# A change to a kernel

A Trainium2 kernel in raw Bass. Each change is traced through the code before it is run; then its result is given, and at the end why.

## The inputs

From the reference program:

~~~python
D_MODEL = 1024
BATCH = 1
SEQ = 1024
DEPTH = 1
GRID_W = 64
CTX_LEN = 256
N_MOD = 6
D_MIX = D_MODEL
D_REC = D_MIX // 2
REC_HEADS = 8
REC_HEAD_DIM = D_REC // REC_HEADS
CONV_W = 4
LRU_C = 8.0
D_POOL = D_MIX // 4
POOL_WINDOWS = (2, 4, 8, 16)
POOL_GROUP = D_POOL // len(POOL_WINDOWS)
D_FOUR = D_MIX - D_REC - D_POOL
FOUR_HEADS = 4
FOUR_HEAD_DIM = D_FOUR // FOUR_HEADS
D_IN = 2 * D_REC + D_POOL + D_FOUR
N_GROUPS = 4
EXPERTS_PER_GROUP = 4
N_EXPERTS = N_GROUPS * EXPERTS_PER_GROUP
TOP_K_EXPERT = 2
D_EXPERT = 512
EPS = 1e-6
kernel_name = 'hybrid_rglru_pool_fourier_hmoe_dit'
~~~

The reference program's inputs, by name, type and shape:

~~~text
x: float32 [1, 1024, 1024]
c: float32 [1, 1024]
ctx: float32 [1, 256, 1024]
c_ctx: float32 [1024]
mod_w: float32 [1, 1024, 6144]
mod_b: float32 [1, 6144]
norm_mix_g: float32 [1, 1024]
norm_ffn_g: float32 [1, 1024]
w_in: float32 [1, 1024, 1536]
conv_w: float32 [1, 4, 512]
conv_b: float32 [1, 512]
rec_gate_a_w: float32 [1, 2, 8, 64, 64]
rec_gate_a_b: float32 [1, 2, 512]
rec_gate_x_w: float32 [1, 2, 8, 64, 64]
rec_gate_x_b: float32 [1, 2, 512]
rec_lambda: float32 [1, 2, 512]
pool_w: float32 [1, 4, 64, 64]
pool_scale: float32 [1, 256]
fourier_w: float32 [1, 4, 64, 64]
w_out: float32 [1, 1024, 1024]
router_group_w: float32 [1, 1024, 4]
router_group_b: float32 [1, 4]
router_expert_w: float32 [1, 1024, 16]
router_expert_b: float32 [1, 16]
expert_w_gate: float32 [1, 16, 1024, 512]
expert_w_up: float32 [1, 16, 1024, 512]
expert_w_down: float32 [1, 16, 512, 1024]
final_norm_g: float32 [1024]
~~~

## The kernel

This version passes the check below. Parts that the changes do not touch are left out, as marked.

~~~python
from contextlib import ExitStack
import numpy as np
import concourse.bass as bass
from concourse import mybir
F32 = mybir.dt.float32
F32R = mybir.dt.float32r
BF16 = mybir.dt.bfloat16
I32 = mybir.dt.int32
ALU = mybir.AluOpType
ACT = mybir.ActivationFunctionType
AX = mybir.AxisListType
P = 128
D = 1024
KD = D // P
SEQ = 1024
NT = SEQ // P
CTX = 256
NC_ = CTX // P
ROWS, COLS = 16, 64
D_REC, D_POOL, D_FOUR = 512, 256, 256
D_IN = 2 * D_REC + D_POOL + D_FOUR
NI = D_REC // P
TOT = CTX + SEQ
HALF = 512
# ... lines 25 to 32 left out
NS = MAXT + 3
CO = {}
# ... lines 35 to 48 left out
def constants():
# ... lines 50 to 79 left out
    q = HALF // 2
    even, odd = np.arange(0, HALF, 2), np.arange(1, HALF, 2)
    dft = np.zeros((HALF + 1, HALF))
    dft[0:q] = np.concatenate([np.cos(turn(even, np.arange(q + 1))), np.sin(turn(even, np.arange(1, q)))], axis=1)
    dft[q:HALF] = np.concatenate([np.cos(turn(odd, np.arange(q))), np.sin(turn(odd, np.arange(1, q + 1)))], axis=1)
    dft[HALF, 0:q + 1] = 1.0 - 2.0 * (np.arange(q + 1) % 2)
    return c, dft.astype(np.float32)
def build(nc, x, c, ctx, c_ctx, mod_w, mod_b, norm_mix_g, norm_ffn_g, w_in, conv_w, conv_b, gate_a_w, gate_a_b,
          gate_x_w, gate_x_b, lam, pool_w, pool_scale, fourier_w, w_out, rg_w, rg_b, re_w, re_b, wg, wu, wd,
          final_g, consts, dft, out):
# ... lines 90 to 93 left out
    with es:
# ... lines 95 to 97 left out
        def at(name, shape, dt, off):
            size = int(np.prod(shape[1:])) * (2 if dt == BF16 else 4)
            assert base + off + size <= end, (name, base + off + size - end)
            free_at[0] = max(free_at[0], off + size)
            return nc.alloc_sbuf_tensor_at(name, list(shape), dt, offset=base + off)
        cursor = [0]
        def keep(name, shape, dt=F32):
            off = cursor[0]
            size = int(np.prod(shape[1:])) * (2 if dt == BF16 else 4)
            cursor[0] += (size + 31) // 32 * 32
            return at(name, shape, dt, off)
        def sem(name):
            return es.enter_context(nc.semaphore(name))
        bank = [es.enter_context(nc.psum_tensor(f"bank{i}", [P, HALF], F32)) for i in range(8)]
# ... lines 112 to 117 stand in the diff
        sh_mix = keep("sh_mix", [P, KD, 2])
        silu_c = keep("silu_c", [P, 2, KD])
        rw = keep("rw", [P, KD, NG + NE])
# ... lines 121 to 127 left out
        PHASE = cursor[0]
        def K(name):
            return cst[:, CO[name][0]:CO[name][1]]
        ident, ones = K("ident"), K("ones")
        def V(name, i=None):
            a, b = PV[name]
            return pv[:, a:b] if i is None else pv[:, a + i:a + i + 1]
# ... lines 135 to 148 stand in the diff
        y_hi = at("y_hi", [P, NT, KD, P], F32R, rec0 + 32768)
        w_lo = at("w_lo", [P, KD, D], F32R, PHASE)
        y_lo = at("y_lo", [P, NT, KD, P], F32R, PHASE + 32768)
# ... lines 152 to 155 left out
        U = [at(f"U{d}", [P, TOT], F32, o + 5120 * d) for d in range(2)]; o += 10240
        ZPL = TOT + 6
        zpad = at("zpad", [P, ZPL], F32, o)
# ... lines 159 to 164 stand in the diff
        C1 = at("C1", [P, ROWS, COLS + 16], F32, o + 8192)
        zfold = [at(f"zfold{m}", [P, 2, 2, 256], F32, o + 2016 + 4096 * m) for m in range(2)]
        Vf = at("Vf", [P, 2, 4, 2, P], F32, o + 2016 + 8192); o += 16384
        ctxt = at("ctxt", [P, NC_, D], F32, rec0 + 35840)
        dtab = at("dtab", [P, 4, HALF], F32, rec0 + 4096)
        mwide = [mring[:, q].rearrange("p k n -> p (k n)").rearrange("p (a n) -> p a n", n=D) for q in range(2)]
        mfirst = mwide + [at(f"mfirst{n}", [P, 2, D], F32, PHASE + 8192 * (n - 2))[:] for n in range(2, 6)] + \
# ... lines 172 to 175 left out
        dalt = at("dalt", [1, HALF], F32, rec0 + 14336)
        bdg = at("bdg", [P, 4, NI, P], F32, o); o += 8192
# ... lines 178 to 180 left out
        wfb = at("wfb", [P, 2, P], F32, o); o += 1024
        csw = [cst[:, CO["cos64"][0]:CO["sin64"][1]], wfb[:].rearrange("p m n -> p (m n)")]
        wpb = at("wpb", [P, 2, P], F32, o)
        vmid = at("vmid", [1, 2, P], F32, o); o += 1024
        lamw = at("lamw", [P, 6, 2 * NI], F32, o); o += 192
        hb_ = at("hb_", [P, 4, NI], F32, o); o += 64
# ... lines 187 to 195 left out
        o = PHASE
        Y0, H0 = PHASE + 32768, rec0 + 32768
        raw_gu = [at(f"raw_gu{j}", [P, 2 * D], F32, (Y0, H0)[j % 2] + 24576 * (j // 2)) for j in range(KE)]
        GU = [(Y0 + 8192, H0 + 8192), (Y0 + 16384, H0 + 16384), (PHASE, PHASE + 8192), (PHASE + 16384, PHASE + 24576)]
        gu = [[at(f"gu{j}_{n}", [P, 2 * D], F32R, GU[j][n]) for n in range(2)] for j in range(KE)]
        dn = [[at(f"dn{j}_{n}", [P, D], F32R, PHASE + 73728 + 8192 * j + 4096 * n) for n in range(2)] for j in range(KE)]
# ... lines 202 to 205 left out
        ysc = at("ysc", [P, 2, D], F32, PHASE + 65536)
        oh = at("oh", [P, 2 * NT, P], BF16, PHASE + 65536)
        oh0 = at("oh0", [P, NT, P], BF16, PHASE + 65536 + 4096)
        o = H0 + 32768 + 8544
        sg = at("sg", [P, HALF], F32, o); o += 2048
# ... lines 211 to 250 left out
        s_prow = sem("constants_and_parameters_in")
        s_x = [sem(f"x_in{n}") for n in range(3)]
# ... lines 253 to 259 left out
        s_mod = [sem(f"modw_in{n}") for n in range(4)]
        s_modu = sem("first_modw_used")
        s_modp = sem("late_modw_used_by_pe")
        s_win = [sem(f"win_in{n}") for n in range(3)]
# ... lines 264 to 270 left out
        s_sph, s_spl, s_scr = sem("split_hi"), sem("split_lo"), sem("ffn_scale_ready")
# ... lines 272 to 281 left out
        s_z = sem("z_ready")
# ... lines 283 to 291 left out
        s_gth = sem("gelu_tanh")
        s_gel = sem("gelu_ready")
        s_pd = sem("pool_diff")
# ... lines 295 to 305 left out
        s_mst = sem("mod_row_stored")
# ... lines 307 to 363 left out
        s_tpv = sem("h_ready_vector")
# ... lines 365 to 370 left out
        s_fm = sem("final_mean")
        s_fr = sem("final_root")
        s_fo = sem("final_row")
# ... lines 374 to 380 stand in the diff
        UNITS = [(ct, part) for part in (0, 1) for ct in COLT[0:2]]
        UNITS += [(ct, part) for ct in COLT[2:] for part in ((("c",) if ct[0] == "x" else ()) + (0, 1))]
        UNIT = {u: n for n, u in enumerate(UNITS)}
        GPARTS = [(CTX, HALF), (CTX + HALF, HALF), (0, CTX)]
        GUNITS = [(i, d, g, q) for i in range(NI) for d in range(2) for g in range(2) for q in range(3)]
        NMC = 6 * D // 256
        MORD = (0, 1, 2, 5, 3, 4)
        mod_fill = lambda n: 2 + (n - 2 * MCH) // 2 + 1
        XPARTS = (range(0, 4), range(4, 8), range(8, 10))
        def turned(n):
            return bank[n if n < KD else 4 + n % 4][:, 0:HALF if n < 2 * KD else CTX]
        MCH = D // 256
# ... lines 393 to 396 left out
        def _(sp):
            xv = x[0].rearrange("(t p) d -> p t d", p=P)
            mv = mod_w[0].rearrange("(k p) n -> p k n", p=P)
            def load_mod(n):
                if n < 2 * MCH + 2:
                    sp.wait_ge(s_modu, 4)
                else:
# ... lines 404 to 420 stand in the diff
            sp.dma_start(ctxt[:], ctx[0].rearrange("(t p) d -> p t d", p=P)).then_inc(s_x[2], 16)
            sp.wait_ge(s_z0, 4)
            for d in range(2):
# ... lines 424 to 427 left out
            for h in range(2):
                sp.dma_start(wfb[64 * h:64 * h + 64, :, 64 * h:64 * h + 64],
# ... lines 430 to 436 left out
            everywhere = lambda a: a.partition_broadcast(P).rearrange("p a n -> p (a n)")
            def store_row(i):
# ... lines 439 to 461 stand in the diff
            sp.dma_start(dalt[:], dft[HALF:HALF + 1]).then_inc(s_dalt, 16)
            sp.dma_start(dtab[:], dft[0:HALF].rearrange("(k p) n -> p k n", p=P)).then_inc(s_dft, 16)
            sp.dma_start(xr[0][:], xv[:, 0]).then_inc(s_xr[0], 16)
            for h in range(2):
# ... lines 466 to 471 stand in the diff
            x1v = x1_d[0:SEQ].rearrange("(t p) d -> p t d", p=P)
            xnv = xn_d.rearrange("(t p) d -> p t d", p=P)
            def load_gate_up(e, j):
                for g, w in enumerate((wg, wu)):
                    sp.dma_start(raw_gu[j][:, g * D:(g + 1) * D].rearrange("p (k n) -> p k n", n=HALF),
# ... lines 477 to 480 left out
            for t in range(NT):
# ... lines 482 to 491 left out
                if t + NX < NT:
                    sp.wait_ge(s_x1d[t % NX], 16 * (t // NX + 1))
                    sp.wait_ge(s_t2, 2 * t + 2)
                    sp.dma_start(xr[t % NX][:], xv[:, t + NX]).then_inc(s_xr[t % NX], 16)
# ... lines 496 to 538 left out
        def _(pool):
# ... lines 540 to 542 left out
            pool.memset(wfb[:], 0.0).then_inc(s_z0, 1)
            pool.memset(wpb[:], 0.0).then_inc(s_z0, 1)
            pool.wait_ge(s_prow, 16 * (len(PV) + 1))
            pool.tensor_copy(tri_b[:], K("tri")).then_inc(s_tri, 1)
            pool.tensor_copy(ones_b[:], ones).then_inc(s_tri, 1)
            pool.tensor_copy(tokb[:, 0:2 * NT], K("tok128")).then_inc(s_tri, 1)
            pool.tensor_copy(tokb[:, 2 * NT:], K("tokp")).then_inc(s_tri, 1)
            chain = [0]
            def link(ins):
                chain[0] += 1
                ins.then_inc(s_pc, 1)
# ... lines 554 to 556 left out
            for m in range(2):
                z = yT[:, :, 4 + m, :]
                pool.wait_ge(s_zu, UNIT[(("p", m), 1)] + 1)
                if m == 1:
                    pool.wait_ge(s_pd, 1)
# ... lines 562 to 587 left out
                pool.tensor_tensor(z4, C0[:, :, 0:COLS].rearrange("p (t r) c -> p t r c", r=2), z4,
                                   ALU.subtract).then_inc(s_pd, 1)
# ... lines 590 to 649 left out
        def _(pe):
            pe.wait_ge(s_prow, 16 * (len(PV) + 1))
            pe.transpose(bank[7][:, 0:NPV], prow[0:NPV, :], ident[0:NPV, 0:NPV]).then_inc(s_pvp, 1)
            pe.wait_ge(s_silu, 1)
            def first_mod(n):
                m, q = n // MCH, n % MCH
                pe.wait_ge(s_mod[n // 2], 32)
                for kk in range(2):
                    k = 2 * q + kk
                    for c4 in range(4):
                        mm = pe.matmul(bank[6 + m][32 * c4:32 * c4 + 32, 0:256],
                                       silu_q[:, k].rearrange("p r g -> p (r g)"),
                                       mfirst[n][:, kk, 256 * c4:256 * c4 + 256], start=k == 0, stop=k == KD - 1)
                mm.then_inc(s_modu, 1)
            def turn_in(n):
                if KD - 2 <= n < KD:
                    pe.wait_ge(s_scsh, 1)
                if n >= KD:
                    pe.wait_ge(s_tpa if n % 2 == 0 else s_tpv, (n - 4) // 2 + 1)
                part, k = n // KD, n % KD
                for t in range(4 if part < 2 else NC_):
                    src = xt[:, 4 * part + t] if part < 2 else ctxt[:, t]
                    mm = pe.transpose(turned(n)[:, t * P:(t + 1) * P], src[:, k * P:(k + 1) * P], ident)
                mm.then_inc(s_tpe, 1)
            def mod_columns(m):
                pe.wait_ge(s_mcol, m + 1)
                for j in range(2):
                    mm = pe.matmul(bank[6][:, 256 + 8 * (2 * m + j):256 + 8 * (2 * m + j + 1)],
# ... lines 678 to 689 stand in the diff
            def z_unit(n, part, steps=range(KD)):
                ct = COLT[n]
                u = UNIT[(ct, part)]
                if 0 in steps:
# ... lines 694 to 704 stand in the diff
                    mm.then_inc(s_z, 1)
            def z_tile(n):
                for part in ((("c",) if COLT[n][0] == "x" else ()) + (0, 1)):
                    z_unit(n, part)
            turn_in(KD - 2)
            turn_in(KD - 1)
            z_unit(0, 0)
            z_unit(1, 0, range(0, 4))
# ... lines 713 to 715 left out
            z_unit(1, 0, range(4, KD))
            for n in range(KD + 4, 2 * KD):
                turn_in(n)
            z_unit(0, 1)
# ... lines 720 to 722 left out
            z_unit(1, 1, range(0, 4))
            for n in range(2 * KD + 4, 3 * KD):
                turn_in(n)
            z_unit(1, 1, range(4, KD))
            pe.wait_ge(s_tpa, 3 * KD // 2)
            pe.wait_ge(s_tpv, 3 * KD // 2)
            pe.wait_ge(s_bd, 16 * 12)
# ... lines 730 to 736 stand in the diff
                if d == 0:
                    pe.wait_ge(s_conv, i + 1)
                for g in range(2):
                    for q, (a, w) in enumerate(GPARTS):
                        n = GUNITS.index((i, d, g, q))
                        if n >= 3:
# ... lines 743 to 761 stand in the diff
                            mm = pe.matmul(bank[7][32 * c4:32 * c4 + 1, h * P:(h + 1) * P], ident[0:NPV, r:r + 1],
                                           prow[0:NPV, :], start=False, stop=h == 1)
                    mm.then_inc(s_mprod, 1)
            def pool_products():
                pe.wait_ge(s_pd, 2)
# ... lines 767 to 777 left out
            def middle_row(m):
                pe.wait_ge(s_zu, UNIT[(("f", m), 1)] + 1)
                pe.matmul(bank[5][0:1, m * P:(m + 1) * P], (zf0, zf1)[m][:, HALF:HALF + 1], csw[m][:, 0:P], start=True,
                          stop=True).then_inc(s_vm, 1)
            def feature_product(m):
                pe.wait_ge(s_fold, m + 1)
                for j in range(2):
                    u = NU + 2 * m + j
                    pe.wait_ge(s_zu, u - 3)
                    for i in range(2):
                        for g in range(2):
                            a = (2 * i + g) * P
                            mm = pe.matmul(bank[u % 4][:, a:a + P], zfold[m][:, g, j, i * P:(i + 1) * P],
                                           csw[m][:, g * P:(g + 1) * P], start=True, stop=True)
                    mm.then_inc(s_z, 1)
            def token_transform(m):
# ... lines 794 to 798 left out
                    b, w = FB[m][i // 2], 257 - i // 2
                    pe.matmul(b[:, 0:w], Vf[:, m, i, 0], dtab[:, i, 0:w], start=i % 2 == 0, stop=False)
                    pe.matmul(b[:, w:], Vf[:, m, i, 1], dtab[:, i, w:], start=False, stop=i == 3)
# ... lines 802 to 817 stand in the diff
                else:
                    z_unit(10, 0, range(0, 4))
                gates(i, 1)
            z_unit(10, 0, range(4, KD))
            z_unit(10, 1)
            pool_products()
            middle_row(0)
            z_tile(11)
            feature_product(0)
            pe.wait_ge(s_scr, 1)
# ... lines 828 to 840 left out
            def out_half(t, h, steps=range(KD)):
# ... lines 842 to 846 left out
                for k in steps:
                    if u == 0:
                        pe.wait_ge(s_spl, 1 + max(SPLIT.index(("w", k)), SPLIT.index(("y", k))))
                    cols, b = slice(h * HALF, (h + 1) * HALF), bank[(u + 2) % 4]
# ... lines 851 to 863 left out
            def logits(t, h):
# ... lines 865 to 867 left out
                for c4 in range(4):
                    mm = pe.matmul(bank[6][32 * c4:32 * c4 + 32, 0:P], rw2[:, 4 * h + c4, :], h2[:, 4 * h + c4, :],
# ... lines 870 to 872 left out
            def logit_sum(t):
# ... lines 874 to 876 left out
                pe.matmul(bank[7][:, 0:NG + NE], lgq[:], K("four"), start=True, stop=True).then_inc(s_lgp, 1)
# ... lines 878 to 938 left out
            def gate_up(E, par, j):
# ... lines 940 to 942 left out
                for g, kk in order:
                    k, a = 2 * j + kk, g * D + kk * HALF
                    w_hi, w_lo = gu[j][0][:, a:a + HALF], gu[j][1][:, a:a + HALF]
# ... lines 946 to 957 left out
            def down(s, E, j):
# ... lines 959 to 962 left out
                for h in range(2):
                    w_hi = dn[j][0][:, h * HALF:(h + 1) * HALF]
                    w_lo = dn[j][1][:, h * HALF:(h + 1) * HALF]
# ... lines 966 to 997 left out
            for j in range(KE):
                down(W - 1, NE - 1, j)
# ... lines 1000 to 1006 stand in the diff
                     ("convw", conv_w[0].rearrange("k (i q) -> (k i) q", q=P)), ("convb", rows(conv_b[0])),
# ... lines 1008 to 1017 stand in the diff
            A_(lamw[:, 1], lamw[:, 0], ACT.Exp, scale=-1.0).then_inc(s_lame, 1)
            def squares(b):
                act.wait_ge(s_x[b], 16)
                for t in XPARTS[b]:
                    src = xt[:, t] if t < NT else ctxt[:, t - NT]
                    if t >= 2:
                        act.wait_ge(s_ss, t - 1)
                    A_(AA[t % 2][:, 0:D], src, ACT.Square, accum_out=stat[:, t:t + 1]).then_inc(s_ss, 1)
                act.wait_ge(s_ms, b + 1)
                cols = stat[:, XPARTS[b][0]:XPARTS[b][-1] + 1]
                A_(cols, cols, ACT.Sqrt).then_inc(s_sq, 1)
            def h_units(part):
                for n in range(part * KD, (part + 1) * KD, 2):
                    k, g = n % KD, part // 2
                    dst = hTc[:, k, :] if part == 2 else hT[:, part, k, :]
                    act.wait_ge(s_tpe, n + 1)
                    A_(dst, turned(n), ACT.Identity, scale=sc_mix[:, k, g:g + 1],
                       bias=sh_mix[:, k, g:g + 1]).then_inc(s_tpa, 1)
            squares(0)
            act.wait_ge(s_modu, MCH)
            A_(mquart[:, 0], bank[6][:, 0:256], ACT.Copy).then_inc(s_mcol, 1)
# ... lines 1039 to 1044 left out
            def take_p(m, part):
                u = UNIT[(("p", m), part)]
                act.wait_ge(s_z, u + 1)
                A_(yT[:, 4 * part:4 * part + 4, 4 + m, :], bank[u % 4][:].rearrange("p (t n) -> p t n", n=P),
                   ACT.Copy).then_inc(s_zu, 1)
            for part in (0, 1):
                take_p(0, part)
# ... lines 1052 to 1058 stand in the diff
                    act.wait_ge(s_z0, 4)
                else:
                    act.wait_ge(s_conv, i)
                if i >= 2:
                    act.wait_ge(s_y, i - 1)
                for part in parts:
                    u = UNIT[(("x", i), part)]
                    act.wait_ge(s_z, u + 1)
                    w = CTX if part == "c" else HALF
                    zo = 2 if part == "c" else CTX + 5 + part * HALF
                    uo = 0 if part == "c" else CTX + part * HALF
# ... lines 1070 to 1081 stand in the diff
                    A_(gt[:, part * HALF:(part + 1) * HALF], bank[u % 4][:], ACT.Square).then_inc(s_zu, 1)
            def gelu_tanh(i):
                act.wait_ge(s_gp, i + 1)
                A_(gt[:], gt[:], ACT.Tanh, scale=GELU_C).then_inc(s_gth, 1)
            def take_f(m, part):
                u = UNIT[(("f", m), part)]
                act.wait_ge(s_z, u + 1)
                A_((zf0, zf1)[m][:, part * HALF:(part + 1) * HALF], bank[u % 4][:], ACT.Copy).then_inc(s_zu, 1)
            def rec_gates(i):
                if i >= 1:
                    act.wait_ge(s_y, i)
                else:
                    act.wait_ge(s_lamc, 1)
                for d in range(2):
                    for g in range(2):
                        for q, (a, w) in enumerate(GPARTS):
                            n = GUNITS.index((i, d, g, q))
                            act.wait_ge(s_g, n + 1)
                            A_((RH, IH)[g][d][:, a:a + w], bank[4 + n % 3][:, 0:w], ACT.Tanh, scale=0.5,
                               bias=hb_[:, 2 * d + g, i:i + 1]).then_inc(s_gu, 1)
                    act.wait_ge(s_gu, GUNITS.index((i, d, 1, 2)) + 1)
                    A_(AA[d][:], RH[d][:], ACT.Exp, scale=lamw[:, 5, d * NI + i:d * NI + i + 1],
                       bias=lamw[:, 5, d * NI + i:d * NI + i + 1])
                    A_(RH[d][:], RH[d][:], ACT.Tanh, scale=lamw[:, 4, d * NI + i:d * NI + i + 1],
                       bias=lamw[:, 4, d * NI + i:d * NI + i + 1]).then_inc(s_ra, 1)
            def rec_root(i):
                for d in range(2):
                    act.wait_ge(s_rm, 2 * i + d + 1)
                    A_(RH[d][:], RH[d][:], ACT.Sqrt, scale=0.25).then_inc(s_rr, 1)
# ... lines 1111 to 1129 stand in the diff
                act.wait_ge(s_vm, m + 1)
                A_(vmid[:, m], bank[5][0:1, m * P:(m + 1) * P], ACT.Copy).then_inc(s_vmc, 1)
            def take_even(m):
# ... lines 1133 to 1143 stand in the diff
                else:
                    if 4 <= k < 6:
                        act.wait_ge(s_py, 2 * (k - 4) + 2)
                    if k >= 6:
                        act.wait_ge(s_fy, k - 5)
                    A_(y_hi[:, :, k, :], yT[:, :, k, :], ACT.Copy).then_inc(s_sph, 1)
            act.wait_ge(s_mst, 64)
            take_f(0, 0)
            take_f(0, 1)
            for q in range(4):
                m, h = q // 2, q % 2
                act.wait_ge(s_pm, q + 1)
                A_(yT[:, 4 * h:4 * h + 4, 4 + m, :], bank[6 + q % 2][:].rearrange("p (t n) -> p t n", n=P), ACT.Copy,
                   scale=V("psc", m)).then_inc(s_py, 1)
            take_middle(0)
            act.wait_ge(s_y, NI)
# ... lines 1160 to 1180 left out
            def square_half(t, h):
                hs = slice(h * HALF, (h + 1) * HALF)
                act.wait_ge(s_x1, 2 * t + h + 1)
                A_(xm[t % 2][:, hs], xr[t % NX][:, hs], ACT.Square,
                   accum_out=stat[:, 10 + 2 * t + h:11 + 2 * t + h]).then_inc(s_ss2, 1)
            def root(t):
                act.wait_ge(s_ms2, t + 1)
                A_(stat[:, 44 + t:45 + t], stat[:, 44 + t:45 + t], ACT.Sqrt, bias=stat[:, 60:61]).then_inc(s_rt2, 1)
            def take_turned(t, h):
# ... lines 1190 to 1192 left out
                A_(h2[:, 4 * h:4 * h + 4, :], bank[4 + h][:].rearrange("p (k n) -> p k n", n=P),
                   ACT.Copy).then_inc(s_h2, 1)
            def hi_gate_up(e1, j):
                act.wait_ge(s_rgu[j], 32 * e1 + 32)
                A_(gu[j][0][:], raw_gu[j][:], ACT.Copy).then_inc(s_hgu, 1)
            def quarters(t):
# ... lines 1199 to 1201 left out
                A_(lgq[:], bank[6][:, 0:P], ACT.Copy).then_inc(s_lgc, 1)
# ... lines 1203 to 1220 left out
            A_(R_["d"], R_["d"], ACT.Exp).then_inc(s_e2, 1)
            act.wait_ge(s_e1, 2)
            A_(R_["ex"], R_["ex"], ACT.Exp).then_inc(s_e2, 1)
            for j in range(2, KE):
                hi_gate_up(0, j)
            def hi_down(e1, j):
                act.wait_ge(s_rdn[j], 16 * e1 + 16)
                A_(dn[j][0][:], raw_dn[j][:], ACT.Copy).then_inc(s_hdn, 1)
            def hi_rows(q, p2, r):
                act.wait_ge(s_xgt, 2 * q + r + 1)
                A_(xp[:, p2, 0, 4 * r:4 * r + 4, :], bank[(3, 6)[r]][:].rearrange("p (k n) -> p k n", n=P),
                   ACT.Copy).then_inc(s_xgh, 1)
# ... lines 1233 to 1245 left out
            def tanh_and_rows(s, nxt):
                act.wait_ge(s_gate, s + 1)
                A_(sg[:], bank[0][:], ACT.Tanh, scale=0.5).then_inc(s_sg, 1)
                for r in range(2):
                    hi_rows(s + 1, nxt, r)
            def hidden_hi(s):
                act.wait_ge(s_hT, s + 1)
                A_(hp[:, 0], bank[7][:].rearrange("p (k n) -> p k n", n=P), ACT.Copy).then_inc(s_hfr, 1)
# ... lines 1254 to 1259 left out
            A_(sg[:], bank[0][:], ACT.Tanh, scale=0.5).then_inc(s_sg, 1)
# ... lines 1261 to 1288 left out
            def final_square(n, src):
                if n >= 2:
                    act.wait_ge(s_fs, n - 1)
                A_(fj[n % 2][:], src, ACT.Square, accum_out=stat[:, 28 + n:29 + n]).then_inc(s_fs, 1)
            def final_root(b):
                act.wait_ge(s_fm, b + 1)
                cols = stat[:, FCOLS[b][0]:FCOLS[b][-1] + 1]
                A_(cols, cols, ACT.Sqrt).then_inc(s_fr, 1)
# ... lines 1297 to 1307 left out
        def _(dve):
            chain = [0]
            def link(ins):
                chain[0] += 1
                ins.then_inc(s_dv, 1)
# ... lines 1313 to 1356 left out
            def h_units(part):
                for n in range(part * KD + 1, (part + 1) * KD, 2):
# ... lines 1359 to 1361 left out
                    ts(dst, turned(n), sc_mix[:, k, g:g + 1],
                       sh_mix[:, k, g:g + 1], ALU.mult, ALU.add).then_inc(s_tpv, 1)
            scale_rows(0)
            mb_ = V("modb").unsqueeze(2)
            for m, to in ((0, sh_mix), (1, sc_mix)):
                if m == 1:
                    dve.wait_ge(s_modu, 2 * MCH)
# ... lines 1369 to 1382 left out
            def conv(i):
                dve.wait_ge(s_zu, UNIT[(("x", i), 1)] + 1)
                for a, b, w in ((0, 0, CTX), (CTX, CTX + 3, SEQ)):
                    u = U[i % 2][:, a:a + w]
                    for tap in (0, 1, 3):
                        ins = stt(out=u, in0=zpad[:, b + tap:b + tap + w], scalar=V("convw", tap * NI + i), in1=u,
                                  op0=ALU.mult, op1=ALU.add)
                        if tap != 3:
                            link(ins)
                ins.then_inc(s_conv, 1)
            def gelu_poly(i):
                dve.wait_ge(s_zu, UNIT[(("g", i), 1)] + 1)
# ... lines 1395 to 1408 left out
            def rec_scan(i):
                for d in range(2):
# ... lines 1411 to 1414 left out
                    else:
                        r = lambda b_, lo, hi: b_[:, lo:hi][:, ::-1]
                        link(dve.tensor_tensor_scan(r(RH[1], 0, CTX), r(AA[1], 0, CTX), r(IH[1], 0, CTX), 0.0,
                                                    ALU.mult, ALU.add))
                        link(dve.tensor_tensor_scan(r(RH[1], CTX, TOT), r(AA[1], CTX, TOT), r(IH[1], CTX, TOT),
                                                    RH[1][:, 0:1], ALU.mult, ALU.add))
                link(tt(RH[0][:, CTX:], RH[0][:, CTX:], RH[1][:, CTX:], ALU.add))
# ... lines 1422 to 1436 stand in the diff
                    tt(y_lo[:, :, k, :], yT[:, :, k, :], y_hi[:, :, k, :].bitcast(F32), ALU.subtract).then_inc(s_spl, 1)
            def fold(m):
                zf = (zf0, zf1)[m]
                dve.wait_ge(s_zu, UNIT[(("f", m), 1)] + 1)
                for g, op in enumerate((ALU.add, ALU.subtract)):
                    tt(zfold[m][:, g, 0, 1:256], zf[:, 2:HALF:2], zf[:, HALF + 2::2][:, ::-1], op)
                    tt(zfold[m][:, g, 1, :], zf[:, 1:HALF:2], zf[:, HALF + 1::2][:, ::-1], op)
                dve.memset(zfold[m][:, 1, 0, 0:1], 0.0)
                dve.tensor_copy(zfold[m][:, 0, 0, 0:1], zf[:, 0:1]).then_inc(s_fold, 1)
            def four_sums(m):
# ... lines 1447 to 1449 left out
                tt(cp[:, 1, 0:256], ev[:, 0:256], od[:, 0:256], ALU.subtract)
                tt(sp2[:, 0, 1:256], od[:, 256:511], ev[:, 257:HALF], ALU.add)
                tt(sp2[:, 1, 1:256], od[:, 256:511], ev[:, 257:HALF], ALU.subtract)
                dve.memset(sp2[:, :, 0:1], 0.0)
                dve.tensor_copy(cp[:, :, 256:257], ev[:, 256:257].unsqueeze(1).to_broadcast([P, 2, 1]))
                link(dve.tensor_copy(sp2[:, :, 256:257], od[:, 511:HALF].unsqueeze(1).to_broadcast([P, 2, 1])))
                two = lambda a: a.rearrange("p (t n) -> p t n", n=P)
                y = lambda t: yT[:, t:t + 2, 6 + m, :]
                tt(y(0), two(cp[:, 0, 0:256]), two(sp2[:, 0, 0:256]), ALU.add)
                tt(y(6)[:, ::-1, ::-1], two(cp[:, 0, 1:257]), two(sp2[:, 0, 1:257]), ALU.subtract)
                tt(y(2)[:, ::-1, ::-1], two(cp[:, 1, 1:257]), two(sp2[:, 1, 1:257]), ALU.add)
                tt(y(4), two(cp[:, 1, 0:256]), two(sp2[:, 1, 0:256]), ALU.subtract).then_inc(s_fy, 1)
            dve.wait_ge(s_pd, 2)
# ... lines 1463 to 1466 left out
            stt(out=scr[:], in0=scr[:], scalar=1.0, in1=gff[:], op0=ALU.add, op1=ALU.mult).then_inc(s_scr, 1)
# ... lines 1468 to 1486 left out
            def lo_gate_up(e1, j):
                dve.wait_ge(s_hgu, 4 * e1 + j + 1)
                tt(gu[j][1][:], raw_gu[j][:], gu[j][0][:].bitcast(F32), ALU.subtract).then_inc(s_logu[j], 1)
# ... lines 1490 to 1542 left out
            tt(R_["d"], lg, b4(R_["m"]), ALU.subtract).then_inc(s_e1, 1)
# ... lines 1544 to 1548 left out
            tt(R_["ex"], R_["m2"], R_["m1"], ALU.subtract).then_inc(s_e1, 1)
# ... lines 1550 to 1568 left out
            def lo_rows(q, p2, r):
                dve.wait_ge(s_xgh, 2 * q + r + 1)
                tt(xp[:, p2, 1, 4 * r:4 * r + 4, :], bank[(3, 6)[r]][:].rearrange("p (k n) -> p k n", n=P),
                   xp[:, p2, 0, 4 * r:4 * r + 4, :].bitcast(F32), ALU.subtract).then_inc(s_xgr, 1)
# ... lines 1573 to 1607 left out
            ts(rv[:, 1], so[:], K("tokp"), None, ALU.mult).then_inc(s_oh, 1)
# ... lines 1609 to 1626 left out
            for c3 in range(3):
                ins = tt(rg[:, c3], so[:], w3[:, c3].unsqueeze(2).to_broadcast([P, 2 * NT, NS]), ALU.mult)
            ins.then_inc(s_rg, 1)
            def lo_down(e1, j):
                dve.wait_ge(s_hdn, 4 * e1 + j + 1)
                tt(dn[j][1][:], raw_dn[j][:], dn[j][0][:].bitcast(F32), ALU.subtract).then_inc(s_lod[j], 1)
# ... lines 1633 to 1648 left out
            def hidden_lo(s):
                dve.wait_ge(s_hfr, s + 1)
                tt(hp[:, 1], bank[7][:].rearrange("p (k n) -> p k n", n=P), hp[:, 0].bitcast(F32),
                   ALU.subtract).then_inc(s_hps, 1)
# ... lines 1653 to 1743 left out
~~~

## The check

Each version is built for the chip and then run in the instruction-level simulator with its race detector on. The run must end, and the outputs must be finite and agree with the reference within bounds. A version can fail by a data race, a semaphore race, a deadlock, NaN or inf, wrong values, a read of memory that it has not written, or a refusal by the build. The simulator fills memory that was never written with NaN and refuses most reads of bytes that still belong to an earlier tile.

## Change 1, to the kernel above

~~~diff
--- before.py
+++ after.py
@@ -112,6 +112,7 @@
         FB = [(bank[6], bank[7]), (bank[0], bank[1])]
         cst = keep("cst", [P, NCONST])
         pv = keep("pv", [P, NPV])
+        hh_g = at("hh_g", [P, 4, HALF], F32R, cursor[0])
         g2 = keep("g2", [P, D])
         g5 = keep("g5", [P, D])
         sc_mix = keep("sc_mix", [P, KD, 2])
@@ -135,14 +136,18 @@
         o = PHASE
         hT = at("hT", [P, 2, KD, HALF], F32, o)
         wout_sb = at("wout_sb", [P, KD, D], F32, o); o += 32768
+        h_lo = at("h_lo", [P, 2, KD, HALF], F32R, PHASE)
+        hh_y = at("hh_y", [P, NT, KD, P], F32R, o)
+        hc_lo = at("hc_lo", [P, KD, CTX], F32R, o + 32768)
         yT = at("yT", [P, NT, KD, P], F32, o)
         xt = at("xt", [P, NT, D], F32, o); o += 32768
         hTc = at("hTc", [P, KD, CTX], F32, o)
         scr = at("scr", [P, D], F32, o)
         shr = at("shr", [P, D], F32, o + 4096); o += 8192
+        wlo = at("wlo", [P, 3, KD, P], F32R, o)
         wring = at("wring", [P, 3, KD, P], F32, o); o += 12288
-        mring = at("mring", [P, 2, KD, 256], F32, o)
-        gff = at("gff", [P, D], F32, o); o += 16384
+        hh_m = at("hh_m", [P, KD, HALF], F32R, o)
+        mring = at("mring", [P, 2, KD, 256], F32, o); o += 16384
         mquart = at("mquart", [P, 4, 256], F32, o); o += 4096
         rec0 = o
         w_hi = at("w_hi", [P, KD, D], F32R, PHASE + 73728)
@@ -159,6 +164,8 @@
         o += 5152
         gz = [at(f"gz{d}", [P, SEQ], F32, o + 4096 * d) for d in range(2)]
         gt = at("gt", [P, SEQ], F32, o + 8192); o += 12288
+        whi = at("whi", [P, 3, KD, P], F32R, o)
+        gff = at("gff", [P, D], F32, o + 12288)
         P0 = at("P0", [P, 2 * ROWS, COLS], F32, o)
         P1 = at("P1", [P, 2 * ROWS, COLS], F32, o + 8192)
         C0 = at("C0", [P, ROWS, COLS + 16], F32, o)
@@ -374,7 +381,25 @@
         s_out = sem("out_stored")
         s_xl = sem("last_rows_moved")
         s_xla = sem("last_rows_summed")
-        SPLIT = [("y", k) for k in range(6)] + [("w", k) for k in range(KD)] + [("y", 6), ("y", 7)]
+        R0 = 6
+        SPLIT = [("h", a) for a in range(4)] + [("c", a) for a in range(2)] + [("z", R0)]
+        SPLIT += [("h", a) for a in range(4, 8)] + [("z", n) for n in range(R0 + 1, 12)]
+        S0 = len(SPLIT)
+        SPLIT += [("y", k) for k in range(6)] + [("w", k) for k in range(KD)] + [("y", 6), ("y", 7)]
+        def hi_home(n, a):
+            if n == "c":
+                return hh_y[:, :, 2 + a, :]
+            if a >= 4:
+                return hh_m[:, 2 * a - 8:2 * a - 6, :].rearrange("p k (t n) -> p (k t) n", n=P)
+            if a >= 2:
+                return hh_g[:, 2 * a - 4:2 * a - 2, :].rearrange("p k (t n) -> p (k t) n", n=P)
+            return hh_y[:, :, 6 + a, :]
+        def hi_block(part, k):
+            if part == "c":
+                return hi_home("c", k // 4)[:, 2 * (k % 4):2 * (k % 4) + 2]
+            return hi_home("h", (KD * part + k) // 2)[:, 4 * (k % 2):4 * (k % 2) + 4]
+        def lo_block(part, k):
+            return (hc_lo[:, k, :] if part == "c" else h_lo[:, part, k, :]).rearrange("p (t n) -> p t n", n=P)
         COLT = [("p", 0), ("p", 1), ("x", 0), ("g", 0), ("x", 1), ("g", 1), ("x", 2), ("g", 2), ("x", 3), ("g", 3),
                 ("f", 0), ("f", 1)]
         OFF = {"x": 0, "g": D_REC, "p": 2 * D_REC, "f": 2 * D_REC + D_POOL}
@@ -404,17 +429,24 @@
                     sp.wait_ge(s_modp, n - 1 - 2 * MCH)
                 m, c4 = MORD[n // MCH], n % MCH
                 sp.dma_start(mwide[n % 2], mv[:, 2 * c4:2 * c4 + 2, m * D:(m + 1) * D]).then_inc(s_mod[n % 2], 16)
-            for n in range(2 * MCH):
+            def load_first(n):
                 m, c4 = n // MCH, n % MCH
                 sp.dma_start(mfirst[n], mv[:, 2 * c4:2 * c4 + 2, m * D:(m + 1) * D])\
                     .then_inc(s_mod[n // 2], 16)
+            for n in range(2):
+                load_first(n)
+            sp.dma_start(xt[:, 0:4], xv[:, 0:4]).then_inc(s_x[0], 16)
+            for n in range(2, 2 * MCH):
+                load_first(n)
             wv = w_in[0].rearrange("(k p) n -> p k n", p=P)
             def load_win(n):
                 if n >= 3:
                     sp.wait_ge(s_z, UNIT[(COLT[n - 3], 1)] + 1)
                 a = OFF[COLT[n][0]] + COLT[n][1] * P
                 sp.dma_start(wring[:, n % 3], wv[:, :, a:a + P]).then_inc(s_win[n % 3], 16)
+            sp.wait_ge(s_modu, MCH)
             load_win(0)
+            sp.wait_ge(s_modu, MCH + 2)
             load_win(1)
             sp.dma_start(xt[:, 4:8], xv[:, 4:8]).then_inc(s_x[1], 16)
             load_win(2)
@@ -439,23 +471,31 @@
                 sp.wait_ge(s_mrow, i + 1)
                 sp.dma_start(mod_d[i].rearrange("(c n) -> c n", c=4), mquart[0:P:32, i, :]).then_inc(s_mst, 16)
             def spread_row(i):
-                sp.wait_ge(s_mst, 16 * i + 16)
+                sp.wait_ge(s_mst, 64)
                 sp.dma_start((g2, g5, shr, scr)[i][:], everywhere(mod_d[i:i + 1]))\
                     .then_inc((s_g2, s_g2, s_shin, s_scin)[i], 16)
-            for n in range(2):
-                load_mod(2 * MCH + n)
-            for n in range(3, len(COLT)):
+            def load_late(a, b):
+                for n in range(a, b):
+                    load_mod(2 * MCH + n)
+            load_late(0, 2)
+            load_win(3)
+            load_win(4)
+            load_late(2, 7)
+            load_win(5)
+            load_late(7, 11)
+            store_row(0)
+            load_win(6)
+            load_late(11, 15)
+            store_row(1)
+            load_win(7)
+            load_late(15, 16)
+            store_row(2)
+            load_win(8)
+            store_row(3)
+            for n in range(9, len(COLT)):
                 load_win(n)
-                if n >= 5:
-                    load_mod(2 * MCH + 2 * (n - 4))
-                    load_mod(2 * MCH + 2 * (n - 4) + 1)
-                if n in (7, 9, 11):
-                    store_row((n - 7) // 2)
-                if n in (8, 10):
-                    spread_row((n - 8) // 2)
             spread_row(2)
-            store_row(3)
-            sp.wait_ge(s_modp, 4 * MCH)
+            sp.wait_ge(s_pd, 2)
             sp.dma_start(gff[:], everywhere(norm_ffn_g[0:1])).then_inc(s_scin, 16)
             spread_row(3)
             sp.wait_ge(s_y, NI)
@@ -466,6 +506,8 @@
                 sp.wait_ge(s_z, UNIT[(COLT[-1], h)] + 1)
                 sp.dma_start(wout_sb[:, 4 * h:4 * h + 4],
                              w_out[0].rearrange("(k p) n -> p k n", p=P)[:, 4 * h:4 * h + 4]).then_inc(s_wout[h], 16)
+            for i in range(2):
+                spread_row(i)
             sp.wait_ge(s_dftu, 2)
             for t in range(1, NX):
                 sp.dma_start(xr[t][:], xv[:, t]).then_inc(s_xr[t], 16)
@@ -678,12 +720,14 @@
                                    mquart[:, m, j * P:(j + 1) * P],
                                    ident.rearrange("p (c r) -> p c r", c=4)[:, :, 0:2], start=True, stop=True)
                 mm.then_inc(s_mtr, 1)
-            for n in range(6):
+            for n in range(MCH):
                 first_mod(n)
             mod_columns(0)
             pe.wait_ge(s_xs, 4)
             for n in range(KD - 2):
                 turn_in(n)
+            for n in range(MCH, 2 * MCH - 2):
+                first_mod(n)
             first_mod(6)
             first_mod(7)
             mod_columns(1)
@@ -694,11 +738,22 @@
                     pe.wait_ge(s_win[n % 3], 16 * (n // 3 + 1))
                     if u >= 4:
                         pe.wait_ge(s_zu, u - 3)
+                    if n >= R0:
+                        pe.wait_ge(s_spl, SPLIT.index(("z", n)) + 1)
                 o_ = bank[u % 4][:, 0:CTX] if part == "c" else bank[u % 4][:]
                 for k in steps:
                     if (ct, part) in ((("p", 0), 0), (("p", 0), 1), (("x", 0), "c")):
                         c_ = KD * (2 if part == "c" else part) + k
                         pe.wait_ge(s_tpa if k % 2 == 0 else s_tpv, c_ // 2 + 1)
+                    if n >= R0:
+                        if n == R0 and k % 2 == 0:
+                            pe.wait_ge(s_spl, SPLIT.index(("c", k // 4) if part == "c" else ("h", 4 * part + k // 2)) + 1)
+                        w_h, w_l = whi[:, n % 3, k, :], wlo[:, n % 3, k, :]
+                        x_h, x_l, oz = hi_block(part, k), lo_block(part, k), o_.rearrange("p (t n) -> p t n", n=P)
+                        pe.matmul(oz, w_h, x_h, start=k == 0, stop=False)
+                        pe.matmul(oz, w_h, x_l, start=False, stop=False)
+                        mm = pe.matmul(oz, w_l, x_h, start=False, stop=k == KD - 1)
+                        continue
                     src = hTc[:, k, :] if part == "c" else hT[:, part, k, :]
                     mm = pe.matmul(o_, wring[:, n % 3, k, :], src, start=k == 0, stop=k == KD - 1)
                 if KD - 1 in steps:
@@ -730,7 +785,7 @@
             pe.wait_ge(s_pv, 1)
             for m in range(2):
                 for q, name in enumerate(("cos64", "sin64")):
-                    mm = pe.matmul(bank[7][:, (2 * m + q) * P:(2 * m + q + 1) * P], K(name), wfb[:, m, :],
+                    mm = pe.matmul(bank[5][:, (2 * m + q) * P:(2 * m + q + 1) * P], K(name), wfb[:, m, :],
                                    start=True, stop=True)
             mm.then_inc(s_csw, 1)
             def gates(i, d):
@@ -743,19 +798,18 @@
                             pe.wait_ge(s_gu, n - 2)
                         pe.matmul(bank[4 + n % 3][:, 0:w], bdg[:, 2 * d + g, i, :], U[i % 2][:, a:a + w],
                                   start=True, stop=True).then_inc(s_g, 1)
-            def mod_pair(j):
-                i = j // 2
-                if j % 2 == 0 and i:
+            def late_mod(s):
+                i, n = s // MCH, 2 * MCH + s
+                if s % MCH == 0 and i:
                     pe.wait_ge(s_mrow, i)
-                for n in (2 * MCH + 2 * j, 2 * MCH + 2 * j + 1):
-                    pe.wait_ge(s_mod[n % 2], 16 * mod_fill(n))
-                    for h in range(2):
-                        k = 2 * (n % MCH) + h
-                        for c4 in range(4):
-                            mm = pe.matmul(bank[7][32 * c4:32 * c4 + 1, 0:256], silu_c[:, 0, k:k + 1],
-                                           mwide[n % 2][:, h, 256 * c4:256 * c4 + 256], start=k == 0, stop=False)
-                    mm.then_inc(s_modp, 1)
-                if j % 2:
+                pe.wait_ge(s_mod[n % 2], 16 * mod_fill(n))
+                for h in range(2):
+                    k = 2 * (n % MCH) + h
+                    for c4 in range(4):
+                        mm = pe.matmul(bank[7][32 * c4:32 * c4 + 1, 0:256], silu_c[:, 0, k:k + 1],
+                                       mwide[n % 2][:, h, 256 * c4:256 * c4 + 256], start=k == 0, stop=False)
+                mm.then_inc(s_modp, 1)
+                if s % MCH == MCH - 1:
                     for c4 in range(4):
                         for h in range(2):
                             r = PV["modb"][0] + KD * MORD[i + 2] + 2 * c4 + h
@@ -802,16 +856,32 @@
                 pe.wait_ge(s_vmc, m + 1)
                 pe.wait_ge(s_dalt, 16)
                 pe.matmul(FB[m][0][:, 0:257], vmid[:, m], dalt[:, 0:257], start=False, stop=True).then_inc(s_dftu, 1)
-            z_tile(2)
+            def unit_and_mods(n, part, s):
+                z_unit(n, part, range(0, 4))
+                late_mod(s)
+                z_unit(n, part, range(4, KD))
+                late_mod(s + 1)
+            late_mod(0)
+            late_mod(1)
+            z_unit(2, "c")
+            unit_and_mods(2, 0, 2)
+            unit_and_mods(2, 1, 4)
             pe.wait_ge(s_cswc, 1)
-            mod_pair(0)
             for i in range(NI):
-                if i:
+                if i == 1:
+                    unit_and_mods(4, 0, 10)
+                    unit_and_mods(4, 1, 12)
+                elif i:
                     z_unit(2 * i + 2, 0)
                     z_unit(2 * i + 2, 1)
-                    mod_pair(2 * i)
-                z_tile(2 * i + 3)
-                mod_pair(2 * i + 1)
+                if i == 0:
+                    unit_and_mods(3, 0, 6)
+                    unit_and_mods(3, 1, 8)
+                elif i == 1:
+                    unit_and_mods(5, 0, 14)
+                    z_unit(5, 1)
+                else:
+                    z_tile(2 * i + 3)
                 gates(i, 0)
                 if i < NI - 1:
                     z_unit(2 * i + 4, "c")
@@ -1000,7 +1070,6 @@
         @block.scalar
         def _(act):
             A_ = act.activation
-            xv = x[0].rearrange("(t p) d -> p t d", p=P)
             rows = lambda a: a.rearrange("(r q) -> r q", q=P)
             prows = [("c", rows(c[0])), ("cc", rows(c_ctx)), ("gmix", rows(norm_mix_g[0])),
                      ("gffn", rows(norm_ffn_g[0])), ("modb", rows(mod_b[0])),
@@ -1008,10 +1077,9 @@
                      ("ba", gate_a_b[0].rearrange("d (i q) -> (d i) q", q=P)),
                      ("bx", gate_x_b[0].rearrange("d (i q) -> (d i) q", q=P)),
                      ("lam", lam[0].rearrange("d (i q) -> (d i) q", q=P)), ("psc", rows(pool_scale[0]))]
+            act.dma_start(cst[:], consts).then_inc(s_prow, 16)
             for name, src in prows:
                 act.dma_start(prow[PV[name][0]:PV[name][1], :], src).then_inc(s_prow, 16)
-            act.dma_start(cst[:], consts).then_inc(s_prow, 16)
-            act.dma_start(xt[:, 0:4], xv[:, 0:4]).then_inc(s_x[0], 16)
             act.wait_ge(s_pv, 1)
             A_(silu_c[:].rearrange("p a k -> p (a k)"), pv[:, 0:2 * KD], ACT.Tanh, scale=0.5).then_inc(s_sil, 1)
             act.wait_ge(s_lam, 1)
@@ -1052,7 +1120,7 @@
                 take_p(1, part)
             act.wait_ge(s_csw, 1)
             for m in range(2):
-                ins = A_(csw[m], bank[7][:, 256 * m:256 * m + 256], ACT.Copy)
+                ins = A_(csw[m], bank[5][:, 256 * m:256 * m + 256], ACT.Copy)
             ins.then_inc(s_cswc, 1)
             def take_x(i, parts):
                 if i == 0:
@@ -1070,12 +1138,12 @@
                     A_(zpad[:, zo:zo + w], bank[u % 4][:, 0:w], ACT.Copy)
                     A_(U[i % 2][:, uo:uo + w], bank[u % 4][:, 0:w], ACT.Identity, scale=V("convw", 2 * NI + i),
                        bias=V("convb", i)).then_inc(s_zu, 1)
-            def take_g(i):
+            def take_g(i, parts):
                 if i >= 2:
                     act.wait_ge(s_y, i - 1)
                 if i >= 1:
                     act.wait_ge(s_gel, i)
-                for part in (0, 1):
+                for part in parts:
                     u = UNIT[(("g", i), part)]
                     act.wait_ge(s_z, u + 1)
                     A_(gz[i % 2][:, part * HALF:(part + 1) * HALF], bank[u % 4][:], ACT.Copy)
@@ -1111,19 +1179,60 @@
             def mod_row(i):
                 act.wait_ge(s_mprod, i + 1)
                 A_(mquart[:, i], bank[7][:, 0:256], ACT.Copy).then_inc(s_mrow, 1)
-            for i in range(NI):
+            flat = lambda a: a.rearrange("p k (t n) -> p (k t) n", n=P)
+            def early_hi_part(what, a):
+                if what == "z":
+                    act.wait_ge(s_win[a % 3], 16 * (a // 3 + 1))
+                    if a == R0:
+                        act.wait_ge(s_pd, 2)
+                    A_(whi[:, a % 3], wring[:, a % 3], ACT.Copy).then_inc(s_sph, 1)
+                elif what == "c":
+                    act.wait_ge(s_tpv, 3 * KD // 2)
+                    A_(hi_home("c", a), flat(hTc[:, 4 * a:4 * a + 4]), ACT.Copy).then_inc(s_sph, 1)
+                else:
+                    act.wait_ge(s_tpv, KD)
+                    if a == 4:
+                        act.wait_ge(s_modp, 4 * MCH)
+                    A_(hi_home("h", a), flat(hT[:, a // 4, 2 * (a % 4):2 * (a % 4) + 2]), ACT.Copy).then_inc(s_sph, 1)
+            take_x(0, ("c", 0))
+            mod_row(0)
+            take_x(0, (1,))
+            take_g(0, (0,))
+            mod_row(1)
+            take_g(0, (1,))
+            rec_gates(0)
+            gelu_tanh(0)
+            for what, a in SPLIT[0:7]:
+                early_hi_part(what, a)
+            take_x(1, ("c",))
+            rec_root(0)
+            take_x(1, (0,))
+            mod_row(2)
+            take_x(1, (1,))
+            take_g(1, (0,))
+            mod_row(3)
+            for what, a in SPLIT[7:11]:
+                early_hi_part(what, a)
+            take_g(1, (1,))
+            rec_gates(1)
+            gelu_tanh(1)
+            early_hi_part("z", 7)
+            for i in range(2, NI):
                 take_x(i, ("c",))
-                if i:
-                    rec_root(i - 1)
+                rec_root(i - 1)
                 take_x(i, (0, 1))
-                take_g(i)
-                mod_row(i)
+                early_hi_part("z", 2 * i + 4)
+                take_g(i, (0,))
+                early_hi_part("z", 2 * i + 5)
+                take_g(i, (1,))
                 rec_gates(i)
                 gelu_tanh(i)
             rec_root(3)
             NU = len(UNITS)
             def take_v(j):
                 act.wait_ge(s_z, NU + j + 1)
+                if j == 0:
+                    act.wait_ge(s_scr, 1)
                 A_(Vf[:, j // 2, 2 * (j % 2):2 * (j % 2) + 2].rearrange("p i g n -> p (i g n)"), bank[(NU + j) % 4][:],
                    ACT.Copy).then_inc(s_zu, 1)
             def take_middle(m):
@@ -1133,11 +1242,9 @@
                 act.wait_ge(s_dftu, m + 1)
                 A_(xm[m][:, 0:HALF], FB[m][0][:], ACT.Copy).then_inc(s_fc, 1)
             def split_hi(i):
-                what, k = SPLIT[i]
+                what, k = SPLIT[S0 + i]
                 if what == "w":
                     act.wait_ge(s_wout[k // 4], 16)
-                    if k == 3:
-                        act.wait_ge(s_scr, 1)
                     if k == 7:
                         act.wait_ge(s_fold, 1)
                     A_(w_hi[:, k, :], wout_sb[:, k, :], ACT.Copy).then_inc(s_sph, 1)
@@ -1422,15 +1529,41 @@
                 tiles = lambda a: a.rearrange("p (t n) -> p t n", n=P)
                 stt(out=yT[:, :, i, :], in0=tiles(gz[i % 2][:]), scalar=0.5, in1=tiles(RH[0][:, CTX:]), op0=ALU.mult,
                     op1=ALU.mult).then_inc(s_y, 1)
+            def early_lo_part(what, a):
+                dve.wait_ge(s_sph, SPLIT.index((what, a)) + 1)
+                if what == "z":
+                    ins = tt(wlo[:, a % 3], wring[:, a % 3], whi[:, a % 3].bitcast(F32), ALU.subtract)
+                elif what == "c":
+                    dve.wait_ge(s_z, UNIT[(COLT[R0 - 2], "c")] + 1)
+                    ins = tt(flat(hc_lo[:, 4 * a:4 * a + 4]), flat(hTc[:, 4 * a:4 * a + 4]),
+                             hi_home("c", a).bitcast(F32), ALU.subtract)
+                else:
+                    dve.wait_ge(s_z, UNIT[(COLT[R0 - 1], a // 4)] + 1)
+                    two = lambda h: flat(h[:, a // 4, 2 * (a % 4):2 * (a % 4) + 2])
+                    ins = tt(two(h_lo), two(hT), hi_home("h", a).bitcast(F32), ALU.subtract)
+                ins.then_inc(s_spl, 1)
+            flat = lambda a: a.rearrange("p k (t n) -> p (k t) n", n=P)
             for i in range(NI):
                 conv(i)
+                if i == 1:
+                    for what, a in SPLIT[0:7]:
+                        early_lo_part(what, a)
+                elif i > 1:
+                    early_lo_part("z", 2 * i + 4)
                 gelu_poly(i)
+                if i == 1:
+                    for what, a in SPLIT[7:11]:
+                        early_lo_part(what, a)
+                elif i > 1:
+                    early_lo_part("z", 2 * i + 5)
                 rec_input(i)
                 gelu_end(i)
+                if i == 1:
+                    early_lo_part("z", 7)
                 rec_scan(i)
             def split_lo(i):
-                what, k = SPLIT[i]
-                dve.wait_ge(s_sph, i + 1)
+                what, k = SPLIT[S0 + i]
+                dve.wait_ge(s_sph, S0 + i + 1)
                 if what == "w":
                     tt(w_lo[:, k, :], wout_sb[:, k, :], w_hi[:, k, :].bitcast(F32), ALU.subtract).then_inc(s_spl, 1)
                 else:
~~~

### Trace

1. The diff, in order.
   - New views: `hh_g` (under g2/g5), `h_lo`/`hc_lo` (on hT/hTc), `hh_y` (on yT/xt), `wlo` (on wring), `hh_m` (on mring), `whi` and moved `gff` (on P0/P1).
   - SPLIT gets an early prefix, with S0 and the hi/lo block helpers.
   - SP: x rows 0-3 load moved from ACT, throttle waits, new order of late modulation loads, w_in loads, row stores and spreads.
   - PE: `first_mod` reordered, three-product z units for n >= 6, csw moved to bank 5, `late_mod` in bank 7.
   - ACT: constants first, take order changed, `early_hi_part`, an `s_scr` wait moved.
   - DVE: `early_lo_part`, S0 offsets.

2. Sizes. `hh_g` is 4*512*4 = 8192 bytes, exactly g2 plus g5. `hh_m` is 16384 bytes, the mring size. `whi` is 12288 and gff 4096, together P0 plus P1. These add no new top to the map.

3. Start-up. Can `sp.wait_ge(s_modu, MCH + 2)` hang? PE runs `first_mod` 0-3, `mod_columns(0)`, `turn_in` 0-5, then `first_mod` 4 and 5. The turns wait `s_xs` 4, which needs x rows 0-3, issued by SP before the wait. `first_mod` 4 and 5 need loads issued before it too. It opens. mfirst 2-5 lie on hT, but DVE waits `s_modu` 2*MCH before making sc_mix, so h is written after those reads.

4. csw in bank 5. The last turned tiles left banks 4-7 by `s_tpa`/`s_tpv` 12, waited by PE. `gates(0,0)` writes bank 5 only after `s_cswc`. Bank 7 takes `late_mod(0)` after the same waits. Each row group after the first starts after `wait_ge(s_mrow, i)`, and its start flags act on separate quadrants 32*c4.

5. Units are numbered x0: 4-6, g0: 7-8, x1: 9-11, g1: 12-13, x2: 14-16, g2: 17-18, x3: 19-21, g3: 22-23, f0: 24-25, f1: 26-27. PE still issues them in that order, and ACT retires them in that order.

6. Does the late modulation chain cycle? `load_mod` for s waits `s_modp` s-1, so the slot of s-2 is free.
   - First: loads 0,1 wait `s_modu` 4; load 2 needs late 0.
   - Middle: late 4 needs `s_mrow` 1. ACT takes x0 parts c and 0, then copies the row that late 3 finished. Load 10 needs `s_modp` 9, from late 8, which needs row 1, copied after g0 part 0.
   - Load 14 needs late 12, which needs `s_mrow` 3. Before that copy ACT does seven early splits and `rec_root(0)`. Split ("z",6) needs `load_win(6)`, which SP issues before loads 11-14 with `s_z` 9, and `s_pd` 2, which Pool reaches from the p units. No cycle.
   - Last: load 15 needs late 13. `load_win(8)` needs `s_z` 14, reached after late 15.

7. DVE at i = 1 waits `s_z` 13 for h 0-3 after `conv(1)`. g1 part 0 needs wring 5, old h and `s_zu` 9, and `late_mod(14)` stands between its halves. Then `gelu_poly(1)` needs `s_zu` 14; ACT supplies it after h 4-7, whose `s_modp` 16 wait is met by PE before g1 part 1. PE's z6 c waits `s_spl` 7, before that poly. z7 waits 12, after `gelu_end(1)`, which needs `gelu_tanh(1)` and gates already issued. For i = 3: win 10 needs `s_z` 19, win 11 needs 22, and both precede the uses. The chain advances.

8. Is the in-place split ordered against the fp32 readers? h_lo part 0 waits unit 12 done, part 1 unit 13, hc_lo unit 9; these are the last old-style readers of each. ACT's earlier hi read is ordered by `s_sph`. ACT reads even k written by ACT itself with only an `s_tpv` wait in the helper. The Trainium skill's PSUM and DVE pages put completion on semaphores, so this matters: ACT has already waited `s_z` for x0, which PE raised after `s_tpa` 12. Ordered.

9. hi homes. c sits in yT slots 2,3. `rec_scan(2)` writes slot 2 after `gates(2,1)`, which PE issues after z8 c, the last c reader; the TensorE page states matmuls complete in program order. h 0,1 sit in slots 6,7, rewritten only by `four_sums` after z11. Slots 4,5 hold pool data and are disjoint. hh_g is overwritten by the g2/g5 spreads after both `s_z` waits on f1. hh_m is first written after `s_modp` 16. shr (second half of hTc) is spread after `load_win(11)`, hence after x3.

10. Weight slots. `load_win(n)` waits for PE to finish n-3, and ACT waits the load, so whi and wlo slots turn over safely. The first whi write waits `s_pd` 2. zfold0 covers bytes 2016-6112 of the region, slots 0 and 1 (n = 9, 10), after f0 is taken; zfold1 covers 6112-10208, after f1 is taken. Vf starts at 10208, after a product that follows z11; gff at 12288-16384 is protected by the new `s_scr` wait at j = 0.

11. Removed `s_scr` at w split k = 3: gff no longer lies there, but hh_m does, and f1 part 1 reads it. `s_wout[0]` proves only f1 part 0. The order must come from ACT lines left out before the w splits. Split k = 2 already covers wring slot 2, read by the same f1 part 1, so k = 3 comes later on the same engine; k >= 4 waits `s_wout[1]`. The deciding line for k = 2 is not printed.

12. Shapes. `hi_home` is [P,8,128] in every arm; h takes 4 rows by k % 2, c takes 2 rows by k % 4. lo blocks and `oz` give 4 or 2 by 128. All new F32R operands are written under F32R names by ACT or DVE. PE's `SPLIT.index(("w", k))` is absolute, matching the S0 offset in DVE. Callers of `split_hi` are left out.

13. Weighing. No cycle, unordered access or unwritten read appears. The riskiest new access is h_lo over hT, closed by the `s_z` wait on unit 12 or 13. What remains is hidden placement of zf1, xr and the split calls. The forecast is a pass.

Verdict before the run: it passes the check (chance of passing: 77 in 100).

### Result

The version passed the check. It also gave the right result on a Trainium2 chip.

## Why change 1 passed

A near version failed with a semaphore race:

~~~text
SemaphoreRace: SP (I-295) waits for semaphore $165 mod_row_stored >= 48, which can be met by SP (I-265) (incremented it to 16), SP (I-277) (incremented it to 32), SP (I-283) (incremented it to 48) and also by SP (I-277) (incremented it to 32), SP (I-283) (incremented it to 48), SP (I-287) (incremented it to 64): on hardware the wait may pass after either.
~~~

From that version to this one:

~~~diff
--- before.py
+++ after.py
@@ -472,5 +472,5 @@
                 sp.dma_start(mod_d[i].rearrange("(c n) -> c n", c=4), mquart[0:P:32, i, :]).then_inc(s_mst, 16)
             def spread_row(i):
-                sp.wait_ge(s_mst, 16 * i + 16)
+                sp.wait_ge(s_mst, 64)
                 sp.dma_start((g2, g5, shr, scr)[i][:], everywhere(mod_d[i:i + 1]))\
                     .then_inc((s_g2, s_g2, s_shin, s_scin)[i], 16)
~~~

The easiest place to break was the handoff of modulation rows through `mod_d`. All four `store_row` calls add 16 to the single semaphore `s_mst`, and SP now issues all four before any `spread_row`. With the near version's `16 * i + 16`, `spread_row(2)` waited for 48 while four stores worth 64 could be in flight. The message shows exactly this: the SP wait (I-295) for `mod_row_stored >= 48` can be met by I-265, I-277, I-283, or by I-277, I-283, I-287. The rule comes from the message and the Trainium skill's DMA page: completions on one queue are not ordered, and DMAs sharing a semaphore can fill each other's count. The wait could therefore pass with a store not yet landed, possibly row 2 itself.

The old kernel spread row i before storing row i+1, so no later store could contribute and `16 * i + 16` was exact. Now `sp.wait_ge(s_mst, 64)` needs every increment, which no subset can supply. It cannot block for ever on SP order, since all four stores are issued before `spread_row(2)`. Rows 0 and 1 are spread later under the same full count.

The trace in hindsight. The forecast was right. The trace never tested `s_mst`, though: step 1 mentions "row stores and spreads", and no later step compares the wait of 64 with four stores of 16. Step 13's "unordered access" claim thus did not cover the riskiest place. Steps 6 to 10 recount correctly, including `s_z` 9, 14, 19 and 22 and the zfold and Vf bytes, and they close the slot and in-place hazards. Step 11 rested on left-out lines before `split_hi`, and step 12 left the callers of `split_hi` open. The pass shows no simulator fault there; the chip result shows only that the outputs came out right.

To carry over. When DMA stores that share one semaphore are moved ahead of the reads of their data, recheck each wait: a count below the total issued so far no longer names a particular store, unless the increments it leaves out are ordered after the ones it counts.
